# A change to a kernel

A Trainium2 kernel in Tile. Each change is traced through the code before it is run; then its result is given, and at the end why.

## The inputs

From the reference program:

~~~python
D_MODEL = 1024
BATCH = 1
SEQ = 256
DEPTH = 2
CHUNK = 64
Q_BLOCK = 128
ATTN_HEADS = 4
ATTN_WIDTH = D_MODEL // 2
ATTN_HEAD_DIM = ATTN_WIDTH // (2 * ATTN_HEADS)
POOL_WINDOWS = (2, 4, 8, 16)
POOL_GROUPS = len(POOL_WINDOWS)
POOL_WIDTH = D_MODEL // 4
POOL_GROUP_DIM = POOL_WIDTH // POOL_GROUPS
LRU_WIDTH = D_MODEL // 4
LRU_BLOCKS = 4
LRU_BLOCK_DIM = LRU_WIDTH // LRU_BLOCKS
LRU_C = 8.0
CONV_WIDTH = 4
MIX_WIDTH = ATTN_WIDTH + POOL_WIDTH + LRU_WIDTH
IN_WIDTH = 3 * ATTN_WIDTH + POOL_WIDTH + 2 * LRU_WIDTH
IN_SPLITS = (ATTN_WIDTH, 2 * ATTN_WIDTH, 3 * ATTN_WIDTH,
             3 * ATTN_WIDTH + POOL_WIDTH, 3 * ATTN_WIDTH + POOL_WIDTH + LRU_WIDTH)
D_FF = ((8 * D_MODEL // 3 + 127) // 128) * 128
N_EXPERTS = 8
TOP_K = 2
MOE_BLOCK = 256
LN_EPS = 1e-5
HEAD_NORM_EPS = 1e-5
kernel_name = 'hybrid_diffattn_pool_rglru_moe_deepnorm'
~~~

The reference program's inputs, by name, type and shape:

~~~text
x: float32 [1, 256, 1024]
w_in: float32 [2, 1024, 2304]
w_out: float32 [2, 1024, 1024]
attn_lambda: float32 [2, 4, 64]
attn_subln_g: float32 [2, 128]
pool_w: float32 [2, 4, 64, 64]
pool_scale: float32 [2, 256]
conv_w: float32 [2, 4, 256]
conv_b: float32 [2, 256]
lru_wa: float32 [2, 4, 64, 64]
lru_ba: float32 [2, 256]
lru_wi: float32 [2, 4, 64, 64]
lru_bi: float32 [2, 256]
lru_lambda: float32 [2, 256]
ln1_g: float32 [2, 1024]
ln1_b: float32 [2, 1024]
ln2_g: float32 [2, 1024]
ln2_b: float32 [2, 1024]
ffn_w_gate: float32 [1, 1024, 2816]
ffn_w_up: float32 [1, 1024, 2816]
ffn_w_down: float32 [1, 2816, 1024]
router_w: float32 [1, 1024, 8]
moe_w_gate: float32 [1, 8, 1024, 2816]
moe_w_up: float32 [1, 8, 1024, 2816]
moe_w_down: float32 [1, 8, 2816, 1024]
~~~

## The kernel

This version passes the check below.

~~~python
import math
from contextlib import ExitStack, nullcontext
import concourse.bass as bass
from concourse import mybir
from concourse._compat import with_exitstack
from concourse.masks import make_identity
F32 = mybir.dt.float32
F32R = mybir.dt.float32r
I32 = mybir.dt.int32
AF = mybir.ActivationFunctionType
ALU = mybir.AluOpType
AX = mybir.AxisListType
PSUM = bass.MemoryType.PSUM
P = 128
T = 256
NT = T // P
D = 1024
KD = D // P
DEPTH = 2
HEADS = 4
HD = 64
ATT = 512
LRU_C = 8.0
DFF = 2816
NE = 8
LN_EPS = 1e-5
HEAD_EPS = 1e-5
ALPHA = (2.0 * DEPTH) ** 0.25
NEG = -1.0e30
FC = 512
RAW_BUFS = 7
MORE_BUFS = 4
SPLIT_BUFS = 6
def bcast_rows(ap, offset, n):
    return bass.AP(tensor=ap.tensor, offset=ap.offset + offset, ap=[[0, P], [1, n]])
@with_exitstack
def trunk(ctx, tc, x, w_in, w_out, col_params, row_params, block_params,
          ln1_g, ln1_b, ln2_g, ln2_b, ffn_w_gate, ffn_w_up, ffn_w_down,
          router_w, moe_w_gate, moe_w_up, moe_w_down, out):
    nc = tc.nc
    vec, act, gp, pe = nc.vector, nc.scalar, nc.gpsimd, nc.tensor
    const = ctx.enter_context(tc.tile_pool(name="const", bufs=1))
    rawp = ctx.enter_context(tc.tile_pool(name="rawp", bufs=RAW_BUFS))
    hip = ctx.enter_context(tc.tile_pool(name="hip", bufs=SPLIT_BUFS))
    lop = ctx.enter_context(tc.tile_pool(name="lop", bufs=SPLIT_BUFS))
    dense = ctx.enter_context(ExitStack())
    mid = dense.enter_context(tc.tile_pool(name="mid", bufs=1))
    accp = dense.enter_context(tc.tile_pool(name="accp", bufs=4, space=PSUM))
    mmp = dense.enter_context(tc.tile_pool(name="mmp", bufs=3, space=PSUM))
    tpp = dense.enter_context(tc.tile_pool(name="tpp", bufs=1, space=PSUM))
    rings = [rawp] * RAW_BUFS
    taken = [0]
    def raw_tile(shape):
        pool = rings[taken[0] % len(rings)]
        taken[0] += 1
        raw = pool.tile(shape, F32, tag="raw", name="raw")
        return raw
    def weight(src, halves=False):
        _, na, nb = src.shape
        raw = raw_tile([P, na, nb])
        for s in (slice(0, na // 2), slice(na // 2, na)) if halves else (slice(0, na),):
            nc.sync.dma_start(raw[:, s, :], src[:, s, :])
        parts = []
        for a0 in range(0, na, na // 2):
            s = slice(a0, a0 + na // 2)
            hi = hip.tile([P, na // 2, nb], F32R, tag="hi", name="hi")
            act.copy(hi, raw[:, s, :])
            lo = lop.tile([P, na // 2, nb], F32R, tag="lo", name="lo")
            vec.tensor_sub(lo, raw[:, s, :], hi.bitcast(F32))
            parts += [(hi[:, i, :], lo[:, i, :]) for i in range(na // 2)]
        return parts
    def part(w, s):
        return w[0][:, s], w[1][:, s]
    def cols(w, c0, n):
        return w[:, c0:c0 + n].rearrange("(k p) n -> p k n", p=P)
    def rows(w, k0, n):
        return w[k0 * P:(k0 + n) * P, :].rearrange("(k p) n -> p k n", p=P)
    def split_to(hi, lo, src):
        act.copy(hi, src)
        vec.tensor_sub(lo, src, hi.bitcast(F32))
    def after(instruction):
        return tc.issue_after(instruction.ins) if instruction is not None else nullcontext()
    def mm3(ps, lhs, rhs, first, last):
        (lh, ll), (rh, rl) = lhs, rhs
        pe.matmul(ps, lh, rh, start=first, stop=False)
        pe.matmul(ps, ll, rh, start=False, stop=False)
        return pe.matmul(ps, lh, rl, start=False, stop=last)
    x_nat = const.tile([P, NT, D], F32, tag="x_nat", name="x_nat")
    ident = const.tile([P, P], F32, tag="ident", name="ident")
    make_identity(nc, ident)
    NPAR = 36
    base = {nm: 16 + 4 * i for i, nm in enumerate(("conv_b", "ba", "bi", "lam", "psc"))}
    par = mid.tile([P, NPAR], F32, tag="par", name="par")
    negl = mid.tile([P, DEPTH], F32, tag="negl", name="negl")
    clam = mid.tile([P, 4], F32, tag="clam", name="clam")
    gsub = mid.tile([P, DEPTH, P], F32, tag="gsub", name="gsub")
    rt_raw = const.tile([P, KD, NE], F32, tag="rt_raw", name="rt_raw")
    cnt = mid.tile([P, 2, T], F32, tag="cnt", name="cnt")
    bd = mid.tile([P, 3, DEPTH, 2, P], F32, tag="bd", name="bd")
    def pcol(nm, l, h):
        c = base[nm] + 2 * l + h
        return par[:, c:c + 1]
    def conv_col(l, j, h):
        c = (l * 4 + j) * 2 + h
        return par[:, c:c + 1]
    expo = const.tile([P, 8], F32, tag="expo", name="expo")
    gp.memset(expo, -0.5)
    def rsqrt(dst, src, scale, eps, n):
        gp.tensor_scalar(dst, src, float(scale), float(eps), op0=ALU.mult, op1=ALU.add)
        gp.tensor_tensor(dst, dst, expo[:, :n], op=ALU.pow)
    def layer_norm(ln, xs, dst, g_t, b_t, t):
        st = ln.tile([P, 2, 6], F32, tag="st", name="st", bufs=2)
        for n in range(2):
            vec.bn_stats(st[:, n, :], xs[:, n * 512:(n + 1) * 512])
        mv = ln.tile([P, 2], F32, tag="mv", name="mv", bufs=2)
        vec.bn_aggr(mv, st.rearrange("p a b -> p (a b)"))
        rs = ln.tile([P, 1], F32, tag="rs", name="rs", bufs=2)
        rsqrt(rs, mv[:, 1:2], 1.0, LN_EPS, 1)
        for n in range(2):
            s = slice(n * 512, (n + 1) * 512)
            vec.scalar_tensor_tensor(dst[:, s], xs[:, s], mv[:, 0:1], g_t[:, s], op0=ALU.subtract, op1=ALU.mult)
            vec.scalar_tensor_tensor(dst[:, s], dst[:, s], rs, b_t[:, s], op0=ALU.mult, op1=ALU.add)
    def transposed_split(tpp, src, hi, lo, t):
        for h in range(2):
            tp = tpp.tile([P, 4, P], F32, tag="tp", name="tp")
            for k in range(4):
                pe.transpose(tp[:, k, :], src[:, (4 * h + k) * P:(4 * h + k + 1) * P], ident)
            s = (slice(None), slice(4 * h, 4 * h + 4), slice(t * P, (t + 1) * P))
            split_to(hi[s], lo[s], tp)
    def gb(g, b, l):
        g_b = raw_tile([P, 2, D])
        nc.sync.dma_start(g_b[:, 0, :], bcast_rows(g, l * D, D))
        nc.sync.dma_start(g_b[:, 1, :], bcast_rows(b, l * D, D))
        return g_b[:, 0, :], g_b[:, 1, :]
    def new_xT():
        return (mid.tile([P, KD, T], F32R, tag="xh", name="xh"), mid.tile([P, KD, T], F32R, tag="xl", name="xl"))
    def project(src, c0):
        w = weight(cols(src, c0, 256))
        ps = mmp.tile([P, 2, T], F32, tag="mm", name="mm")
        for c in range(2):
            s = slice(c * P, (c + 1) * P)
            for k in range(KD):
                mm3(ps[:, c, :], part(w[k], s), (xT[0][:, k, :], xT[1][:, k, :]), k == 0, k == KD - 1)
        return ps
    def project_rows(ps, w, t):
        tok = slice(t * P, (t + 1) * P)
        for k in range(KD):
            mm3(ps, (xT[0][:, k, tok], xT[1][:, k, tok]), w[k], k == 0, k == KD - 1)
    def tmp(i, shape, name):
        tile = mid.tile(shape, F32, tag="t%d" % i, name=name)
        return tile
    few = mid.tile([P, 16], F32, tag="few", name="few")
    gp.iota(few, pattern=[[1, 16]], base=1, channel_multiplier=0, allow_small_or_imprecise_dtypes=True)
    vec.reciprocal(few, few)
    for g, w in enumerate((2, 4, 8, 16)):
        s = slice((g % 2) * 64, (g % 2) * 64 + 64)
        gp.memset(cnt[s, g // 2, :], 1.0 / w)
        gp.tensor_copy(cnt[s, g // 2, 0:w], few[s, 0:w])
    par_rows = mid.tile([NPAR, P], F32, tag="t2", name="par_rows")
    lv = mid.tile([P, DEPTH, 2, 2, HD], F32, tag="pT", name="lv")
    gp.memset(bd, 0.0)
    gp.dma_start(par_rows, col_params)
    def load_params():
        for j in range(2):
            s = slice(j * 64, (j + 1) * 64)
            nc.sync.dma_start(bd[s, :, :, :, s].rearrange("c n l h d -> c (n l h) d"),
                              block_params.rearrange("n l (h j) c d -> j c (n l h) d", j=2)[j])
        n = DEPTH * 4 * HD
        nc.sync.dma_start(lv.rearrange("p l a b d -> p (l a b d)"), bcast_rows(row_params, 0, n))
        nc.sync.dma_start(gsub.rearrange("p l d -> p (l d)"), bcast_rows(row_params, n, DEPTH * P))
        nc.sync.dma_start(rt_raw, router_w.rearrange("o (k p) e -> p (o k) e", p=P))
    def params():
        tp = tpp.tile([P, 4, P], F32, tag="tp", name="tp")
        pe.transpose(tp[:, 0, 0:NPAR], par_rows, ident[0:NPAR, 0:NPAR])
        vec.tensor_copy(par, tp[:, 0, 0:NPAR])
        lamc = par[:, base["lam"]:base["lam"] + 4]
        sp = {k: mid.tile([P, 4], F32, tag="sp" + k, name="sp" + k) for k in "atsqp"}
        act.activation(sp["a"], lamc, AF.Abs)
        act.activation(sp["t"], sp["a"], AF.Exp, scale=-1.0)
        vec.tensor_scalar_add(sp["s"], sp["t"], 2.0)
        vec.reciprocal(sp["s"], sp["s"])
        vec.tensor_mul(sp["s"], sp["s"], sp["t"])
        vec.tensor_mul(sp["q"], sp["s"], sp["s"])
        vec.tensor_scalar_mul(sp["p"], sp["q"], 1.0 / 17)
        for n in (15, 13, 11, 9, 7, 5, 3):
            vec.scalar_tensor_tensor(sp["p"], sp["p"], 1.0 / n, sp["q"], op0=ALU.add, op1=ALU.mult)
        vec.scalar_tensor_tensor(sp["p"], sp["p"], 1.0, sp["s"], op0=ALU.add, op1=ALU.mult)
        vec.tensor_scalar(sp["t"], lamc, -1.0, 0.0, op0=ALU.mult, op1=ALU.max)
        vec.scalar_tensor_tensor(sp["p"], sp["p"], 2.0, sp["t"], op0=ALU.mult, op1=ALU.add)
        vec.tensor_scalar_mul(clam, sp["p"], -LRU_C)
    def row_forms():
        lvp = mid.tile([P, DEPTH, 2, HD], F32, tag="lvp", name="lvp")
        vec.tensor_mul(lvp, lv[:, :, :, 0, :], lv[:, :, :, 1, :])
        lvs = mid.tile([P, DEPTH, 2], F32, tag="lvs", name="lvs")
        vec.reduce_sum(lvs, lvp, axis=AX.X)
        lve = mid.tile([P, DEPTH, 2], F32, tag="lve", name="lve")
        act.activation(lve, lvs, AF.Exp)
        for l in range(DEPTH):
            lam_init = 0.8 - 0.6 * math.exp(-0.3 * l)
            vec.scalar_tensor_tensor(negl[:, l:l + 1], lve[:, l, 1:2], -lam_init, lve[:, l, 0:1],
                                     op0=ALU.add, op1=ALU.subtract)
            vec.tensor_scalar_mul(gsub[:, l, :], gsub[:, l, :], 1.0 - lam_init)
    def acc_banks():
        return [[accp.tile([P, 512], F32, tag="acc", name="acc") for n in range(2)] for t in range(NT)]
    def rows_times(pa, t, lhs, w, first, last):
        tok = slice(t * P, (t + 1) * P)
        for n in range(2):
            s = slice(n * 512, (n + 1) * 512)
            for k in range(2):
                mm = mm3(pa[t][n], (lhs[0][:, k, tok], lhs[1][:, k, tok]), part(w[k], s), first and k == 0, last and k == 1)
        return mm
    def residual_norm(pa, g_t, b_t, xs, t):
        for n in range(2):
            s = slice(n * 512, (n + 1) * 512)
            vec.scalar_tensor_tensor(xs[:, t, s], x_nat[:, t, s], ALPHA, pa[t][n], op0=ALU.mult, op1=ALU.add)
        layer_norm(const, xs[:, t, :], x_nat[:, t, :], g_t, b_t, t)
    def mixer(l, mixT, then):
        v = mid.tile([P, NT, ATT], F32, tag="v", name="v")
        if l == 0:
            nc.sync.dma_start(x_nat[:, 0, :], x[0:P, :])
        w = [weight(cols(w_in[l], 2 * ATT, 256), l == 0)]
        if l == 0:
            nc.sync.dma_start(x_nat[:, 1, :], x[P:2 * P, :])
            for t in range(NT):
                transposed_split(tpp, x_nat[:, t, :], xT[0], xT[1], t)
        w += [weight(cols(w_in[l], 2 * ATT + 256, 256))]
        for t in range(NT):
            ps = mmp.tile([P, 2, 256], F32, tag="mm", name="mm")
            for c in range(2):
                project_rows(ps[:, c, :], w[c], t)
            act.copy(v[:, t, :], ps.rearrange("p a b -> p (a b)"))
            if l == 0 and t == 0:
                params()
        ps = project(w_in[l], 1792)
        xr = tmp(0, [P, 2, 3 + T], "xr")
        gp.memset(xr[:, :, 0:3], 0.0)
        act.copy(xr[:, :, 3:], ps)
        qT = mid.tile([P, HEADS, T], F32, tag="qT", name="qT")
        kT = mid.tile([P, HEADS, T], F32, tag="kT", name="kT")
        def qk(dst, c0, c):
            act.copy(dst[:, 2 * c:2 * c + 2, :], project(w_in[l], c0 + 256 * c))
        qk(qT, 0, 0)
        if l == 0:
            load_params()
        qk(kT, ATT, 0)
        if l == 0:
            row_forms()
        xc = tmp(1, [P, 2, T], "xc")
        for h in range(2):
            vec.tensor_scalar(xc[:, h, :], xr[:, h, 0:T], conv_col(l, 0, h), pcol("conv_b", l, h),
                              op0=ALU.mult, op1=ALU.add)
            for j in range(1, 4):
                vec.scalar_tensor_tensor(xc[:, h, :], xr[:, h, j:j + T], conv_col(l, j, h), xc[:, h, :],
                                         op0=ALU.mult, op1=ALU.add)
        gates = {}
        for n, nm, b in ((1, "wa", "ba"), (2, "wi", "bi")):
            pg = mmp.tile([P, 2, T], F32, tag="mm", name="mm")
            for h in range(2):
                pe.matmul(pg[:, h, :], bd[:, n, l, h, :], xc[:, h, :], start=True, stop=True)
            gt = tmp(n + 1, [P, 2, T], "gate_" + nm)
            for h in range(2):
                act.activation(gt[:, h, :], pg[:, h, :], AF.Sigmoid, bias=pcol(b, l, h))
            gates[nm] = gt
        av = tmp(4, [P, 2, T], "av")
        th = tmp(0, [P, 2, T], "th")
        for h in range(2):
            c_ = clam[:, 2 * l + h:2 * l + h + 1]
            act.activation(av[:, h, :], gates["wa"][:, h, :], AF.Exp, scale=c_)
            act.activation(th[:, h, :], gates["wa"][:, h, :], AF.Tanh, scale=c_)
        a2 = tmp(5, [P, 2, T], "a2")
        vec.tensor_mul(a2, av, av)
        vec.scalar_tensor_tensor(a2, a2, 1.0, th, op0=ALU.add, op1=ALU.mult)
        act.activation(a2, a2, AF.Sqrt, scale=-1.0)
        vec.tensor_mul(gates["wi"], gates["wi"], xc)
        vec.tensor_mul(a2, a2, gates["wi"])
        hs = tmp(2, [P, 2, T], "hs")
        for h in range(2):
            vec.tensor_tensor_scan(hs[:, h, :], av[:, h, :], a2[:, h, :], 0.0, op0=ALU.mult, op1=ALU.add)
        ps = project(w_in[l], 2048)
        xg = tmp(0, [P, 2, T], "xg")
        act.copy(xg, ps)
        gl = tmp(1, [P, 2, T], "gl")
        vec.tensor_mul(gl, xg, xg)
        vec.tensor_scalar(gl, gl, 0.044715, 1.0, op0=ALU.mult, op1=ALU.add)
        vec.tensor_mul(gl, gl, xg)
        act.activation(gl, gl, AF.Tanh, scale=math.sqrt(2.0 / math.pi))
        vec.scalar_tensor_tensor(gl, gl, 1.0, xg, op0=ALU.add, op1=ALU.mult)
        vec.scalar_tensor_tensor(gl, gl, 0.5, hs, op0=ALU.mult, op1=ALU.mult)
        split_to(mixT[0][:, 6:8, :], mixT[1][:, 6:8, :], gl)
        qk(qT, 0, 1)
        qk(kT, ATT, 1)
        probs = []
        for b in range(NT):
            ke = (b + 1) * P
            hpb = 512 // ke
            tok = slice(b * P, (b + 1) * P)
            sc = []
            for h0 in range(0, HEADS, hpb):
                for m in range(2):
                    pt = mmp.tile([P, hpb, ke], F32, tag="mm", name="sc")
                    r = slice(m * HD, (m + 1) * HD)
                    for j in range(hpb):
                        pe.matmul(pt[:, j, :], qT[r, h0 + j, tok], kT[r, h0 + j, 0:ke], start=True, stop=True)
                    sc.append((h0, m, pt))
            nm = mid.tile([P, 2, HEADS], F32, tag="nm", name="nm")
            rs = mid.tile([P, 2, HEADS], F32, tag="rs%d" % b, name="rs_")
            pr = mid.tile([P, 2, HEADS, ke], F32, tag="pr%d" % b, name="pr")
            for h0, m, pt in sc:
                hs_ = slice(h0, h0 + hpb)
                vec.memset(pt[0:64, :, ke - 64:ke], NEG)
                vec.tensor_reduce(nm[:, m, hs_], pt, axis=AX.X, op=ALU.max)
                vec.tensor_scalar_mul(nm[:, m, hs_], nm[:, m, hs_], -(HD ** -0.5))
                for j in range(hpb):
                    act.activation(pr[:, m, h0 + j, :], pt[:, j, :], AF.Exp, bias=nm[:, m, h0 + j:h0 + j + 1],
                                   scale=HD ** -0.5, accum_out=rs[:, m, h0 + j:h0 + j + 1])
            ratio = mid.tile([P, HEADS], F32, tag="ratio", name="ratio")
            vec.reciprocal(ratio, rs[:, 1, :])
            vec.scalar_tensor_tensor(ratio, ratio, negl[:, l:l + 1], rs[:, 0, :], op0=ALU.mult, op1=ALU.mult)
            vec.reciprocal(rs[:, 0, :], rs[:, 0, :])
            for h in range(HEADS):
                vec.scalar_tensor_tensor(pr[:, 0, h, :], pr[:, 1, h, :], ratio[:, h:h + 1], pr[:, 0, h, :],
                                         op0=ALU.mult, op1=ALU.add)
            probs.append((pr, rs))
        ps = project(w_in[l], 1536)
        PAD = 16
        L = PAD + T
        up = tmp(6, [P, 2, L], "up")
        gp.memset(up[:, :, 0:PAD], 0.0)
        act.copy(up[:, :, PAD:], ps)
        s2 = tmp(0, [P, 2, L], "s2")
        s4 = tmp(1, [P, 2, L], "s4")
        s8 = tmp(3, [P, L], "s8")
        s16 = tmp(4, [P, L], "s16")
        vec.tensor_add(s2[:, :, 1:L], up[:, :, 1:L], up[:, :, 0:L - 1])
        vec.tensor_add(s4[:, :, 3:L], s2[:, :, 3:L], s2[:, :, 1:L - 2])
        vec.tensor_add(s8[:, 7:L], s4[:, 1, 7:L], s4[:, 1, 3:L - 4])
        vec.tensor_add(s16[:, 15:L], s8[:, 15:L], s8[:, 7:L - 8])
        pm = tmp(5, [P, 2, T], "pm")
        vec.tensor_mul(pm[0:64, 0, :], s2[0:64, 0, PAD:], cnt[0:64, 0, :])
        vec.tensor_mul(pm[64:, 0, :], s4[64:, 0, PAD:], cnt[64:, 0, :])
        vec.tensor_mul(pm[0:64, 1, :], s8[0:64, PAD:], cnt[0:64, 1, :])
        vec.tensor_mul(pm[64:, 1, :], s16[64:, PAD:], cnt[64:, 1, :])
        vec.tensor_sub(pm, pm, up[:, :, PAD:])
        def values(b):
            pr, rs = probs[b]
            pT = mid.tile([P, NT, HEADS, P], F32, tag="pT", name="pT")
            for kt in range(b + 1):
                tp = tpp.tile([P, HEADS, P], F32, tag="tp", name="tp")
                for h in range(HEADS):
                    pe.transpose(tp[:, h, :], pr[:, 0, h, kt * P:(kt + 1) * P], ident)
                act.copy(pT[:, kt, :, :], tp)
            po = mmp.tile([P, HEADS, P], F32, tag="mm", name="mm")
            for h in range(HEADS):
                for kt in range(b + 1):
                    pe.matmul(po[:, h, :], pT[:, kt, h, :], v[:, kt, h * P:(h + 1) * P], start=(kt == 0), stop=(kt == b))
            yo = tmp(b, [P, HEADS, P], "yo")
            sq = tmp(2, [P, P], "sq")
            ms = mid.tile([P, HEADS], F32, tag="ms%d" % b, name="ms")
            for h in range(HEADS):
                act.activation(sq, po[:, h, :], AF.Square, scale=rs[:, 0, h:h + 1], accum_out=ms[:, h:h + 1])
            rr = mid.tile([P, HEADS], F32, tag="rr%d" % b, name="rr")
            rsqrt(rr, ms, 1.0 / (2 * HD), HEAD_EPS, HEADS)
            vec.tensor_mul(rr, rr, rs[:, 0, :])
            for h in range(HEADS):
                vec.scalar_tensor_tensor(yo[:, h, :], po[:, h, :], rr[:, h:h + 1], gsub[:, l, :],
                                         op0=ALU.mult, op1=ALU.mult)
            return yo
        def turn_heads(b, yo):
            tok = slice(b * P, (b + 1) * P)
            tp = tpp.tile([P, HEADS, P], F32, tag="tp", name="tp")
            for h in range(HEADS):
                pe.transpose(tp[:, h, :], yo[:, h, :], ident)
            split_to(mixT[0][:, 0:4, tok], mixT[1][:, 0:4, tok], tp)
        def pool_linear():
            pg = mmp.tile([P, 2, T], F32, tag="mm", name="mm")
            for h in range(2):
                pe.matmul(pg[:, h, :], bd[:, 0, l, h, :], pm[:, h, :], start=True, stop=True)
            for h in range(2):
                act.activation(mixT[0][:, 4 + h, :], pg[:, h, :], AF.Copy, scale=pcol("psc", l, h))
                vec.scalar_tensor_tensor(mixT[1][:, 4 + h, :], pg[:, h, :], pcol("psc", l, h),
                                         mixT[0][:, 4 + h, :].bitcast(F32), op0=ALU.mult, op1=ALU.subtract)
        pa = acc_banks()
        lhs = lambda k0: [m[:, k0:k0 + 2, :] for m in mixT]
        yo0 = values(0)
        w = weight(rows(w_out[l], 6, 2))
        for t in range(NT):
            rows_times(pa, t, lhs(6), w, True, False)
        yo1 = values(1)
        turn_heads(0, yo0)
        pool_linear()
        g_t, b_t = gb(ln1_g, ln1_b, l)
        xs = mid.tile([P, NT, D], F32, tag="pr1", name="xs")
        blocks = (0, 2, 4)
        ws = [weight(rows(w_out[l], k0, 2)) for k0 in blocks]
        mm = None
        for t in range(NT):
            for k0, w in zip(blocks, ws):
                with after(mm if t > 0 and k0 == blocks[0] else None):
                    mm = rows_times(pa, t, lhs(k0), w, False, k0 == blocks[-1])
                if t == 0 and k0 == 2:
                    turn_heads(1, yo1)
            residual_norm(pa, g_t, b_t, xs, t)
            then(t)
    def dense_ffn(then):
        NCH = DFF // 256
        hTs = {}
        def hT_tile(j):
            ht = mid.tile([P, 2, 2, T], F32R, tag=("qT", "kT", "v", "pT")[j % 4], name="hT")
            hTs[j] = (ht[:, 0, :, :], ht[:, 1, :, :])
            return hTs[j]
        def up_part(j):
            pg = project(ffn_w_gate[0], 256 * j)
            sg = tmp(j % 2, [P, 2, T], "sg")
            act.activation(sg, pg, AF.Silu)
            pu = project(ffn_w_up[0], 256 * j)
            vec.tensor_mul(sg, pu, sg)
            split_to(*hT_tile(j), sg)
        def rows_part():
            piece = lambda i: (ffn_w_gate, ffn_w_up)[i % 2][0]
            ws = [weight(cols(piece(i), 256 * (i // 2), 256)) for i in range(3)]
            ps = {}
            for t in range(NT):
                for j in range(2):
                    ps[t, j] = mmp.tile([P, 2, 256], F32, tag="mm", name="mm")
                for i in range(3):
                    project_rows(ps[t, i // 2][:, i % 2, :], ws[i], t)
                rows_h(t, 0, ps[t, 0])
            w = weight(cols(piece(3), 256, 256))
            for t in range(NT):
                project_rows(ps[t, 1][:, 1, :], w, t)
                rows_h(t, 1, ps[t, 1])
        def rows_h(t, j, ps):
            hT = hT_tile(j) if t == 0 else hTs[j]
            sg = tmp(2 + 2 * j + t, [P, 2, P], "sg")
            act.activation(sg, ps[:, 0, :].rearrange("p (a b) -> p a b", a=2), AF.Silu)
            vec.tensor_mul(sg, ps[:, 1, :].rearrange("p (a b) -> p a b", a=2), sg)
            tp = tpp.tile([P, 2, P], F32, tag="tp", name="tp")
            for k in range(2):
                pe.transpose(tp[:, k, :], sg[:, k, :], ident)
            tok = slice(t * P, (t + 1) * P)
            split_to(hT[0][:, :, tok], hT[1][:, :, tok], tp)
        rows_part()
        pa = acc_banks()
        for j in range(2, NCH):
            up_part(j)
            if j < NCH - 1:
                w = weight(rows(ffn_w_down[0], 2 * (j - 2), 2))
                for t in range(NT):
                    rows_times(pa, t, hTs[j - 2], w, j == 2, False)
        g_t, b_t = gb(ln2_g, ln2_b, 0)
        xs = mid.tile([P, NT, D], F32, tag="pr1", name="xs")
        js = range(NCH - 3, NCH)
        ws = [weight(rows(ffn_w_down[0], 2 * j, 2)) for j in js]
        mm = None
        for t in range(NT):
            for j, w in zip(js, ws):
                with after(mm if t > 0 and j == js[0] else None):
                    mm = rows_times(pa, t, hTs[j], w, False, j == NCH - 1)
            residual_norm(pa, g_t, b_t, xs, t)
            then(t)
    def mix_tile():
        return (mid.tile([P, KD, T], F32R, tag="mixh", name="mixh"), mid.tile([P, KD, T], F32R, tag="mixl", name="mixl"))
    xT = new_xT()
    mixT = mix_tile()
    xT_next = []
    def turn_next(t):
        if t == 0:
            xT_next.extend(new_xT())
        transposed_split(tpp, x_nat[:, t, :], *xT_next, t)
    mixer(0, mixT, turn_next)
    xT, xT_next = tuple(xT_next), []
    dense_ffn(turn_next)
    xT = tuple(xT_next)
    mixT = mix_tile()
    R = lambda nm, shape, dt=F32: mid.tile(shape, dt, tag="r_" + nm, name="r_" + nm)
    ltri = R("ltri", [P, NE, NE])
    gp.memset(ltri, 1.0)
    gp.affine_select(ltri, ltri, pattern=[[1, NE], [-1, NE]], compare_op=ALU.is_gt, fill=0.0, base=0, channel_multiplier=0)
    before = R("before", [P, P])
    gp.memset(before, 1.0)
    gp.affine_select(before, before, pattern=[[1, P]], compare_op=ALU.is_gt, fill=0.0, base=0, channel_multiplier=-1)
    ones = R("ones", [P, P])
    gp.memset(ones, 1.0)
    lg = R("lg", [P, NT, NE])
    sel = R("sel", [P, NT, NE])
    place = const.tile([P, NT, NE], F32, tag="place", name="place")
    pp = []
    def route(t):
        xr_ = mid.tile([P, KD, P], F32, tag=("xh", "xl")[t], name="xr_")
        for h in range(2):
            tp = tpp.tile([P, 4, P], F32, tag="tp", name="tp")
            for k in range(4):
                pe.transpose(tp[:, k, :], x_nat[:, t, (4 * h + k) * P:(4 * h + k + 1) * P], ident)
            act.copy(xr_[:, 4 * h:4 * h + 4, :], tp)
        pl = mmp.tile([P, NE], F32, tag="mm", name="mm")
        for k in range(KD):
            pe.matmul(pl, xr_[:, k, :], rt_raw[:, k, :], start=(k == 0), stop=(k == KD - 1))
        vec.tensor_copy(lg[:, t, :], pl)
        le = lg[:, t, :, None].to_broadcast([P, NE, NE])
        lj = lg[:, t, None, :].to_broadcast([P, NE, NE])
        c1 = R("c1", [P, NE, NE])
        c2 = R("c2", [P, NE, NE])
        rank = R("rank", [P, NE])
        vec.tensor_tensor(c1, lj, le, op=ALU.is_gt)
        vec.tensor_tensor(c2, lj, le, op=ALU.is_equal)
        vec.tensor_mul(c2, c2, ltri)
        vec.tensor_add(c1, c1, c2)
        vec.reduce_sum(rank, c1, axis=AX.X)
        vec.tensor_scalar(sel[:, t, :], rank, 2.0, None, op0=ALU.is_lt)
        p_ = mmp.tile([P, NE], F32, tag="mm", name="mm")
        if t > 0:
            pe.matmul(p_, ones, sel[:, 0, :], start=True, stop=False)
        pe.matmul(p_, before, sel[:, t, :], start=(t == 0), stop=True)
        vec.scalar_tensor_tensor(place[:, t, :], p_, 1.0, sel[:, t, :], op0=ALU.add, op1=ALU.mult)
    mixer(1, mixT, route)
    pc = mmp.tile([P, NE], F32, tag="mm", name="mm")
    for t in range(NT):
        pe.matmul(pc, ones, sel[:, t, :], start=(t == 0), stop=(t == NT - 1))
    count = const.tile([P, NE + 1], I32, tag="count", name="count")
    vec.tensor_copy(count[:, 0:NE], pc)
    cmax = R("cmax", [P, 1])
    vec.tensor_reduce(cmax, pc, axis=AX.X, op=ALU.max)
    vec.tensor_copy(count[:, NE:NE + 1], cmax)
    gate = const.tile([P, NT, NE], F32, tag="gate", name="gate")
    nmx = R("nmx", [P, NT])
    vec.tensor_reduce(nmx, lg, axis=AX.X, op=ALU.max, negate=True)
    for t in range(NT):
        act.activation(gate[:, t, :], lg[:, t, :], AF.Exp, bias=nmx[:, t:t + 1])
    vec.tensor_mul(gate, gate, sel)
    den = R("den", [P, NT])
    vec.reduce_sum(den, gate, axis=AX.X)
    vec.reciprocal(den, den)
    vec.tensor_mul(gate, gate, den[:, :, None].to_broadcast([P, NT, NE]))
    dense.close()
    moe = ctx.enter_context(ExitStack())
    psA = moe.enter_context(tc.tile_pool(name="psA", bufs=4, space=PSUM))
    psB = moe.enter_context(tc.tile_pool(name="psB", bufs=2, space=PSUM))
    psC = moe.enter_context(tc.tile_pool(name="psC", bufs=1, space=PSUM))
    psD = moe.enter_context(tc.tile_pool(name="psD", bufs=1, space=PSUM))
    more = moe.enter_context(tc.tile_pool(name="more", bufs=MORE_BUFS))
    rings += [more] * MORE_BUFS
    taken[0] = 0
    mo = moe.enter_context(tc.tile_pool(name="mo", bufs=1))
    slots = mo.tile([P, P], F32, tag="slots", name="slots")
    gp.iota(slots, pattern=[[1, P]], base=1, channel_multiplier=0, allow_small_or_imprecise_dtypes=True)
    xn = (mo.tile([P, NT, D], F32R, tag="xnh", name="xnh"), mo.tile([P, NT, D], F32R, tag="xnl", name="xnl"))
    for t in range(NT):
        split_to(xn[0][:, t, :], xn[1][:, t, :], x_nat[:, t, :])
    acc = x_nat
    act.activation(acc, x_nat, AF.Copy, scale=ALPHA)
    def places(place_cols):
        O = mo.tile([P, NT, 2, P], F32R, tag="O", name="O", bufs=2)
        OT = mo.tile([P, 2, NT, P], F32R, tag="OT", name="OT", bufs=2)
        tp = psC.tile([P, 2, NT, P], F32, tag="tp", name="tp")
        for j in range(2):
            for t in range(NT):
                vec.tensor_scalar(O[:, t, j, :], slots, place_cols[:, t, j:j + 1], None, op0=ALU.is_equal)
                pe.transpose(tp[:, j, t, :], O[:, t, j, :].bitcast(F32), ident)
        act.copy(OT, tp)
        return O, OT
    def gather(O):
        xg = (mo.tile([P, KD, 2, P], F32R, tag="xgh", name="xgh"), mo.tile([P, KD, 2, P], F32R, tag="xgl", name="xgl"))
        for k in range(0, KD, 2):
            for i in range(2):
                ps = psD.tile([P, 2, 2, P], F32, tag="sg", name="ps_g")
                for j in range(2):
                    for t in range(NT):
                        pe.matmul(ps[:, j, :, :], xn[i][:, t, (k + j) * P:(k + j + 1) * P], O[:, t, :, :],
                                  start=(t == 0), stop=(t == NT - 1))
                act.copy(xg[i][:, k:k + 2, :, :], ps)
        return xg
    chunks = [(f, min(FC, DFF - f)) for f in range(0, DFF, FC)]
    def expert_weights(e):
        return [w[0][bass.ds(e, 1), :, :].rearrange("e a b -> (e a) b") for w in (moe_w_gate, moe_w_up, moe_w_down)]
    def up_part(ws, xg, j, f, n, between=None):
        pg = psA.tile([P, FC], F32, tag="gu", name="pg")
        pu = psA.tile([P, FC], F32, tag="gu", name="pu")
        kn = 2048 // n
        for k0 in range(0, KD, kn):
            if k0 + kn == KD and between is not None:
                between()
            for ps, w_ in ((pg, ws[0]), (pu, ws[1])):
                w = weight(cols(w_[k0 * P:(k0 + kn) * P, :], f, n))
                for h in range(0, kn, kn // 2):
                    ks = range(h, h + kn // 2)
                    for k in ks:
                        for i in range(2):
                            pe.matmul(ps[:, :n], xg[i][:, k0 + k, j, :], w[k][0], start=(k0 + k + i == 0), stop=False)
                    for k in ks:
                        pe.matmul(ps[:, :n], xg[0][:, k0 + k, j, :], w[k][1], start=False, stop=(k0 + k == KD - 1))
        return pg, pu
    def glu(pg, pu, n):
        sg = mo.tile([P, FC], F32, tag="sg", name="sg", bufs=2)
        act.activation(sg[:, :n], pg[:, :n], AF.Silu)
        vec.tensor_mul(sg[:, :n], pu[:, :n], sg[:, :n])
        return sg
    def turn(f, n, hh):
        nk = n // P
        tp = psC.tile([P, 4, P], F32, tag="tp", name="tp_h")
        for k in range(nk):
            pe.transpose(tp[:, k, :], hh[:, k * P:(k + 1) * P], ident)
        hT = (mo.tile([P, 4, P], F32R, tag="hTh", name="hTh", bufs=2),
              mo.tile([P, 4, P], F32R, tag="hTl", name="hTl", bufs=2))
        split_to(hT[0][:, :nk, :], hT[1][:, :nk, :], tp[:, :nk, :])
        return hT
    def down_part(ws, py, f, n, hT):
        nk = n // P
        for k0 in range(0, nk, 2):
            w = weight(rows(ws[2], f // P + k0, 2))
            for k in range(2):
                first, last = f + k0 + k == 0, f + (k0 + k + 1) * P == DFF
                halves = [(py[nn], slice(nn * 512, (nn + 1) * 512)) for nn in range(2)]
                for i in range(2):
                    for ps, s in halves:
                        pe.matmul(ps, hT[i][:, k0 + k, :], w[k][0][:, s], start=(first and i == 0), stop=False)
                for ps, s in halves:
                    pe.matmul(ps, hT[0][:, k0 + k, :], w[k][1][:, s], start=False, stop=last)
    def y_banks():
        return [psB.tile([P, 512], F32, tag="y", name="py") for n in range(2)]
    def combine(onehot, gate_cols, py):
        yh = mo.tile([P, D], F32R, tag="yh", name="yh")
        yl = mo.tile([P, D], F32R, tag="yl", name="yl")
        for n in range(2):
            s = slice(n * 512, (n + 1) * 512)
            split_to(yh[:, s], yl[:, s], py[n])
        for t in range(NT):
            for n in range(2):
                s = slice(n * 512, (n + 1) * 512)
                ps = psD.tile([P, 512], F32, tag="sg", name="ps_c")
                pe.matmul(ps, onehot[:, t, :], yh[:, s], start=True, stop=False)
                pe.matmul(ps, onehot[:, t, :], yl[:, s], start=False, stop=True)
                vec.scalar_tensor_tensor(acc[:, t, s], ps, gate_cols[:, t, :], acc[:, t, s], op0=ALU.mult, op1=ALU.add)
    pairs = {}
    def pair(e):
        if e % 2 == 0 and e < NE:
            O, OT = places(place[:, :, e:e + 2])
            pairs[e // 2] = gather(O), OT
    pair(0)
    steps = [(e, f, n) for e in range(NE) for f, n in chunks]
    prev = None
    turned = []
    for step in steps + [None]:
        now = prev
        between = lambda: turned.append(turn(*now[1:]))
        if step is not None:
            e, f, n = step
            pgu = up_part(expert_weights(e), pairs[e // 2][0], e % 2, f, n, between if now else None)
            if f + n == DFF:
                pair(e + 1)
        else:
            between()
        if now is not None:
            e1, f1, n1, _ = now
            if f1 == 0:
                py = y_banks()
            down_part(expert_weights(e1), py, f1, n1, turned.pop())
            if f1 + n1 == DFF:
                combine(pairs[e1 // 2][1][:, e1 % 2, :, :], gate[:, :, e1:e1 + 1], py)
        if step is not None:
            prev = (e, f, n, glu(*pgu, n))
    most = nc.values_load(count[0:1, NE:NE + 1], min_val=0, max_val=T)
    with tc.If(most > P):
        vec.tensor_scalar_add(slots, slots, float(P))
        with tc.For_i(0, NE, 1) as e:
            pg_e = mo.tile([P, 2, NT, 2], F32, tag="pg_e", name="pg_e")
            for j in range(2):
                vec.tensor_copy(pg_e[:, 0, :, j:j + 1], place[:, :, bass.ds(e, 1)])
                vec.tensor_copy(pg_e[:, 1, :, j:j + 1], gate[:, :, bass.ds(e, 1)])
            O, OT = places(pg_e[:, 0, :, :])
            xg = gather(O)
            ws = expert_weights(e)
            py = y_banks()
            for f, n in chunks:
                down_part(ws, py, f, n, turn(f, n, glu(*up_part(ws, xg, 0, f, n), n)))
            combine(OT[:, 0, :, :], pg_e[:, 1, :, 0:1], py)
    g_t, b_t = gb(ln2_g, ln2_b, 1)
    for t in range(NT):
        layer_norm(const, acc[:, t, :], acc[:, t, :], g_t, b_t, t)
        nc.sync.dma_start(out[t * P:(t + 1) * P, :], acc[:, t, :])
_INS = ['x', 'w_in', 'w_out', 'col_params', 'row_params', 'block_params', 'ln1_g', 'ln1_b', 'ln2_g', 'ln2_b',
        'ffn_w_gate', 'ffn_w_up', 'ffn_w_down', 'router_w', 'moe_w_gate', 'moe_w_up', 'moe_w_down']
def kernel(**inputs):
    import numpy as _np
    import concourse.bacc as _bacc
    import concourse.tile as _tile
    from concourse.bass_utils import run_bass_kernel_spmd as _run
    nc = _bacc.Bacc("TRN2", target_bir_lowering=False, num_devices=1)
    inputs = {k: _np.asarray(v) for k, v in inputs.items()}
    inputs['col_params'] = _np.concatenate([inputs[k].reshape(-1, P) for k in (
        'conv_w', 'conv_b', 'lru_ba', 'lru_bi', 'lru_lambda', 'pool_scale')])
    inputs['row_params'] = _np.concatenate([inputs[k].reshape(-1) for k in ('attn_lambda', 'attn_subln_g')])
    inputs['block_params'] = _np.stack([inputs[k] for k in ('pool_w', 'lru_wa', 'lru_wi')])
    arrays, args = {}, []
    for name in _INS:
        a = _np.ascontiguousarray(inputs[name])
        arrays[f"in_{name}_dram"] = a
        h = nc.dram_tensor(f"in_{name}_dram", a.shape, mybir.dt.from_np(a.dtype), kind="ExternalInput").ap()
        args.append(h.rearrange("b s d -> (b s) d") if name == 'x' else h)
    o = nc.dram_tensor("out_0_dram", (1, T, D), F32, kind="ExternalOutput").ap()
    args.append(o.rearrange("b s d -> (b s) d"))
    with _tile.TileContext(nc, schedule_with_timeline_sim=True) as tc:
        trunk(tc, *args)
    r = _run(nc, [arrays], core_ids=[0])
    return r.results[0]["out_0_dram"]
~~~

## The check

Each version is built for the chip and then run in the instruction-level simulator with its race detector on. The run must end, and the outputs must be finite and agree with the reference within bounds. A version can fail by a data race, a semaphore race, a deadlock, NaN or inf, wrong values, a read of memory that it has not written, or a refusal by the build. The simulator fills memory that was never written with NaN and refuses most reads of bytes that still belong to an earlier tile. Tile gives a tile its slot at its first write; tiles of one tag take their slots in the order in which the code first writes them, while other ready work may be reordered; a deadlock over slots is found when the kernel is built.

## Change 1, to the kernel above

~~~diff
--- before.py
+++ after.py
@@ -50,9 +50,10 @@
     tpp = dense.enter_context(tc.tile_pool(name="tpp", bufs=1, space=PSUM))
     rings = [rawp] * RAW_BUFS
     taken = [0]
-    def raw_tile(shape):
-        pool = rings[taken[0] % len(rings)]
-        taken[0] += 1
+    def raw_tile(shape, pool=None):
+        if pool is None:
+            pool = rings[taken[0] % len(rings)]
+            taken[0] += 1
         raw = pool.tile(shape, F32, tag="raw", name="raw")
         return raw
     def weight(src, halves=False):
@@ -108,10 +109,11 @@
     def rsqrt(dst, src, scale, eps, n):
         gp.tensor_scalar(dst, src, float(scale), float(eps), op0=ALU.mult, op1=ALU.add)
         gp.tensor_tensor(dst, dst, expo[:, :n], op=ALU.pow)
-    def layer_norm(ln, xs, dst, g_t, b_t, t):
-        st = ln.tile([P, 2, 6], F32, tag="st", name="st", bufs=2)
-        for n in range(2):
-            vec.bn_stats(st[:, n, :], xs[:, n * 512:(n + 1) * 512])
+    def layer_norm(ln, xs, dst, g_t, b_t, st=None):
+        if st is None:
+            st = ln.tile([P, 2, 6], F32, tag="st", name="st", bufs=2)
+            for n in range(2):
+                vec.bn_stats(st[:, n, :], xs[:, n * 512:(n + 1) * 512])
         mv = ln.tile([P, 2], F32, tag="mv", name="mv", bufs=2)
         vec.bn_aggr(mv, st.rearrange("p a b -> p (a b)"))
         rs = ln.tile([P, 1], F32, tag="rs", name="rs", bufs=2)
@@ -127,8 +129,8 @@
                 pe.transpose(tp[:, k, :], src[:, (4 * h + k) * P:(4 * h + k + 1) * P], ident)
             s = (slice(None), slice(4 * h, 4 * h + 4), slice(t * P, (t + 1) * P))
             split_to(hi[s], lo[s], tp)
-    def gb(g, b, l):
-        g_b = raw_tile([P, 2, D])
+    def gb(g, b, l, pool=None):
+        g_b = raw_tile([P, 2, D], pool)
         nc.sync.dma_start(g_b[:, 0, :], bcast_rows(g, l * D, D))
         nc.sync.dma_start(g_b[:, 1, :], bcast_rows(b, l * D, D))
         return g_b[:, 0, :], g_b[:, 1, :]
@@ -213,7 +215,7 @@
         for n in range(2):
             s = slice(n * 512, (n + 1) * 512)
             vec.scalar_tensor_tensor(xs[:, t, s], x_nat[:, t, s], ALPHA, pa[t][n], op0=ALU.mult, op1=ALU.add)
-        layer_norm(const, xs[:, t, :], x_nat[:, t, :], g_t, b_t, t)
+        layer_norm(const, xs[:, t, :], x_nat[:, t, :], g_t, b_t)
     def mixer(l, mixT, then):
         v = mid.tile([P, NT, ATT], F32, tag="v", name="v")
         if l == 0:
@@ -615,22 +617,39 @@
                         pe.matmul(ps, hT[i][:, k0 + k, :], w[k][0][:, s], start=(first and i == 0), stop=False)
                 for ps, s in halves:
                     pe.matmul(ps, hT[0][:, k0 + k, :], w[k][1][:, s], start=False, stop=last)
+    def last_down_part(ws, py, f, hT):
+        raw = raw_tile([P, 2, D])
+        for nn in range(2):
+            s = slice(nn * 512, (nn + 1) * 512)
+            nc.sync.dma_start(raw[:, :, s], rows(ws[2], f // P, 2)[:, :, s])
+        for nn in range(2):
+            s = slice(nn * 512, (nn + 1) * 512)
+            hi = hip.tile([P, 2, 512], F32R, tag="hi", name="hi")
+            lo = lop.tile([P, 2, 512], F32R, tag="lo", name="lo")
+            split_to(hi, lo, raw[:, :, s])
+            for k in range(2):
+                mm3(py[nn], (hT[0][:, k, :], hT[1][:, k, :]), (hi[:, k, :], lo[:, k, :]), False, k == 1)
     def y_banks():
         return [psB.tile([P, 512], F32, tag="y", name="py") for n in range(2)]
-    def combine(onehot, gate_cols, py):
+    def combine(onehot, gate_cols, py, stats=None):
         yh = mo.tile([P, D], F32R, tag="yh", name="yh")
         yl = mo.tile([P, D], F32R, tag="yl", name="yl")
-        for n in range(2):
-            s = slice(n * 512, (n + 1) * 512)
-            split_to(yh[:, s], yl[:, s], py[n])
-        for t in range(NT):
+        if stats is None:
             for n in range(2):
                 s = slice(n * 512, (n + 1) * 512)
-                ps = psD.tile([P, 512], F32, tag="sg", name="ps_c")
-                pe.matmul(ps, onehot[:, t, :], yh[:, s], start=True, stop=False)
-                pe.matmul(ps, onehot[:, t, :], yl[:, s], start=False, stop=True)
-                vec.scalar_tensor_tensor(acc[:, t, s], ps, gate_cols[:, t, :], acc[:, t, s], op0=ALU.mult, op1=ALU.add)
+                split_to(yh[:, s], yl[:, s], py[n])
+        for t, n in [(t, n) for t in range(NT) for n in range(2)] if stats is None else [(t, n) for n in range(2) for t in range(NT)]:
+            s = slice(n * 512, (n + 1) * 512)
+            if stats is not None and t == 0:
+                split_to(yh[:, s], yl[:, s], py[n])
+            ps = (psD if stats is None else psA).tile([P, 512], F32, tag="sg" if stats is None else "gu", name="ps_c")
+            pe.matmul(ps, onehot[:, t, :], yh[:, s], start=True, stop=False)
+            pe.matmul(ps, onehot[:, t, :], yl[:, s], start=False, stop=True)
+            vec.scalar_tensor_tensor(acc[:, t, s], ps, gate_cols[:, t, :], acc[:, t, s], op0=ALU.mult, op1=ALU.add)
+            if stats is not None:
+                vec.bn_stats(stats[:, t, n, :], acc[:, t, s])
     pairs = {}
+    stats = mo.tile([P, NT, 2, 6], F32, tag="stats", name="stats")
     def pair(e):
         if e % 2 == 0 and e < NE:
             O, OT = places(place[:, :, e:e + 2])
@@ -653,13 +672,18 @@
             e1, f1, n1, _ = now
             if f1 == 0:
                 py = y_banks()
-            down_part(expert_weights(e1), py, f1, n1, turned.pop())
+            if step is None:
+                last_down_part(expert_weights(e1), py, f1, turned.pop())
+                g_t, b_t = gb(ln2_g, ln2_b, 1, more)
+            else:
+                down_part(expert_weights(e1), py, f1, n1, turned.pop())
             if f1 + n1 == DFF:
-                combine(pairs[e1 // 2][1][:, e1 % 2, :, :], gate[:, :, e1:e1 + 1], py)
+                combine(pairs[e1 // 2][1][:, e1 % 2, :, :], gate[:, :, e1:e1 + 1], py, None if step else stats)
         if step is not None:
             prev = (e, f, n, glu(*pgu, n))
     most = nc.values_load(count[0:1, NE:NE + 1], min_val=0, max_val=T)
     with tc.If(most > P):
+        rings[:] = [rawp] * RAW_BUFS
         vec.tensor_scalar_add(slots, slots, float(P))
         with tc.For_i(0, NE, 1) as e:
             pg_e = mo.tile([P, 2, NT, 2], F32, tag="pg_e", name="pg_e")
@@ -673,10 +697,14 @@
             for f, n in chunks:
                 down_part(ws, py, f, n, turn(f, n, glu(*up_part(ws, xg, 0, f, n), n)))
             combine(OT[:, 0, :, :], pg_e[:, 1, :, 0:1], py)
-    g_t, b_t = gb(ln2_g, ln2_b, 1)
+        for t in range(NT):
+            for n in range(2):
+                vec.bn_stats(stats[:, t, n, :], acc[:, t, n * 512:(n + 1) * 512])
     for t in range(NT):
-        layer_norm(const, acc[:, t, :], acc[:, t, :], g_t, b_t, t)
-        nc.sync.dma_start(out[t * P:(t + 1) * P, :], acc[:, t, :])
+        layer_norm(const, acc[:, t, :], acc[:, t, :], g_t, b_t, stats[:, t, :, :])
+        for n in range(1 + t):
+            w = D // (1 + t)
+            (nc.sync, nc.scalar)[n].dma_start(out[t * P:(t + 1) * P, n * w:(n + 1) * w], acc[:, t, n * w:(n + 1) * w])
 _INS = ['x', 'w_in', 'w_out', 'col_params', 'row_params', 'block_params', 'ln1_g', 'ln1_b', 'ln2_g', 'ln2_b',
         'ffn_w_gate', 'ffn_w_up', 'ffn_w_down', 'router_w', 'moe_w_gate', 'moe_w_up', 'moe_w_down']
 def kernel(**inputs):
~~~

### Trace

1. Hunks in order.
 - `raw_tile` gains `pool=None`; with a pool given, `taken[0]` does not advance. Tag "raw", pools `rawp` (7) and `more` (4).
 - `layer_norm` loses `t` and gains `st=None`; with `st` given, the two `bn_stats` are skipped.
 - `gb` passes a pool to `raw_tile`.
 - `residual_norm` drops the argument `t`.
 - `last_down_part` is new: one raw tile, two DMAs by column half, tags "hi"/"lo" with shape [P, 2, 512], six matmuls into each `py[nn]`.
 - `combine` gains `stats`; in that case the loop is n-outer, PSUM comes from psA/"gu", and `bn_stats` is added.
 - A `stats` tile of [P, 2, 2, 6] is added in `mo`.
 - The last step calls `last_down_part` and loads `gb` into `more`.
 - `rings[:]` is narrowed to `rawp` inside the If, and `bn_stats` is redone at the end of the If.
 - Tail: `layer_norm` takes the statistics; the second token tile's output goes out by two queues.

2. Call signatures. `layer_norm` is called in `residual_norm` with five arguments, so `st` is None and a tile is made as before; it is called at the tail with six. No call keeps the old trailing `t`, which would have been taken for `st`. The mixer and dense FFN call `gb` with three arguments, so `pool` is None and the ring path runs. Closed by `if pool is None:`.

3. Last step by hand. `chunks` is 512 five times and then (2560, 256). The final loop trip has `step` None and `now` = (7, 2560, 256, sg). `between()` turns the chunk, so hT slots k = 0, 1 are filled (`nk` = 2). In `last_down_part`, `f // P` = 20 and `rows(ws[2], 20, 2)` covers rows 2560 to 2815, exactly the end of DFF. The raw tile is [P, 2, 1024]; each DMA moves [P, 2, 512], and both halves are written before the matching `split_to(hi, lo, raw[:, :, s])` reads them. Is any hT column unwritten? Only k = 0, 1 are read, and both were written through `hT[0][:, :nk, :]`.

4. Arithmetic of the new block. The old form added hT_hi·w_hi, hT_lo·w_hi and hT_hi·w_lo. `mm3(py[nn], (hT[0], hT[1]), (hi, lo), False, k == 1)` issues lh·rh, ll·rh and lh·rl: the same three products for k = 0, 1. `first` is False, so `start` stays False and the sums add to those of chunks 0 to 4, whose group began at `f1 == 0`. The Trainium skill's PSUM page says a matmul without the first flag accumulates where the written bit is set, and one output must fit one bank. `py[nn]` is one [P, 512] fp32 bank, and all its columns were written from chunk 0 on. The last matmul has `stop` True at k = 1, once per bank. No value differs.

5. Operand shapes for the "hi"/"lo" ring. Earlier tiles are [P, 4, 256] or [P, 1, 1024], 4096 bytes per partition; [P, 2, 512] is also 4096. Two tiles per tag are taken out of six, in the code order hi then lo for each half, and their readers are the matmuls that follow directly. No wait can run backwards: `py` already holds its banks and the hT tile exists.

6. Raw slots. `last_down_part` takes the next ring entry of eleven. `gb(ln2_g, ln2_b, 1, more)` takes a fifth-or-later tile of tag "raw" in `more`, out of the ring's round. Can it wait for ever? Its slot frees when an earlier weight in `more` has been split by ACT and VectorE, and those instructions do not depend on the parameters. The load is traced after the down weights, so those are not behind it in code order. Does a later request collide with it? `g_b` is held until the tail, leaving three slots in `more`, but inside the If `rings[:] = [rawp] * RAW_BUFS` sends every weight to `rawp`. The assignment changes the same list object that `raw_tile` reads. With seven entries, `taken[0] % 7` still always names `rawp`. So no loop-body tile needs the held slot.

7. The mode switch: `None if step else stats`. `step` is a non-empty tuple in every ordinary trip, so `combine` of experts 0 to 6 gets None; only the last gets `stats`, for expert 7, where `f1 + n1` = 2816. The call inside the dynamic loop omits it and gets None.

8. New combine order, by hand: (t, n) runs (0,0), (1,0), (0,1), (1,1). At (0,0) `split_to(yh[:, 0:512], ...)` runs, then two matmuls read that half; (1,0) reuses it. At (0,1) the second half is split before its reads. Every half is written before use. In the other mode both halves are split first, as before, and the t-outer order is kept.

9. PSUM for it: `psA` tag "gu", four slots, [P, 512] against FC = 512, one bank each. The last `pg`, `pu` are read by `glu` in the preceding trip, before the turn, so four `ps_c` tiles find slots as readers end. Bank total is 4 + 2 + 1 (tag "tp" is 2·2·128 fp32 = one bank) + 1 = 8, unchanged. Each `ps_c` has `start=True` on its first matmul, so old bits in the bank do no harm. The vector read takes one PSUM tensor, with `acc` in SBUF.

10. Statistics. `bn_stats(stats[:, t, n, :], acc[:, t, s])` follows the final update of that half. This is a same-engine read after write, which the Trainium skill's VectorE page says needs a semaphore rather than the drain; both accesses are tile accesses, so Tile tracks the dependency and orders it. All four (t, n) pairs are visited, so the 24 fp32 per partition are fully written when the If is not taken. If it is taken, `combine` changes `acc`, and the two loops after the For, still inside the If, rewrite all four. Can stale statistics survive? Only if the recompute lay outside that block or before the For; its indentation puts it after the For and within the If. `stats[:, t, :, :]` rearranged to 12 contiguous elements matches the old `st`.

11. Space in bytes per partition, rounding each tile to 32:
 - const: 8192 + 512 + 256 + 32 + 64 + 64 + 64 + 128 + 64 + 64 = 9440.
 - rawp 57344, hip 24576, lop 24576, more 32768.
 - mo before: 512 + 16384 + 4096 + 4096 + 16384 + 4096 + 8192 + 8192 + 32 = 61984; `stats` adds 96.
 - Total: 210784, against about 208 KiB. It fits with about 2000 to spare.

12. Tail. t = 0: one piece, w = 1024, on sync. t = 1: two pieces, w = 512, on sync and scalar, covering 0:512 and 512:1024. The outputs are disjoint. Both issuers are hardware-descriptor queues for plain copies, and each DMA depends on the normalised `acc`. Normalising in place reads each half before overwriting it, and the mean no longer needs `xs` once `stats` exists. `g_t`, `b_t` are bound in the last trip before their use, and no later assignment intervenes.

13. Weighing. No fault was met in slots, accumulation flags, shapes, ordering or space. The riskiest new access is the parameter tile held in `more` across the conditional loop; it is closed by `rings[:] = [rawp] * RAW_BUFS`. The next riskiest is the statistics after the optional block, closed by the recompute inside the If. The forecast is that the version passes.

Verdict before the run: it passes the check (chance of passing: 92 in 100).

### Result

The version passed the check.

## Why change 1 passed

A near version deadlocked:

~~~text
DeadlockException: Deadlock detected!
Tile raw_11262 (needed by I-11177, BassTileConditionalBlock from kernel.py::684) is waiting for a slot of tag 'raw' (without tag= or offset=, a tile's tag is its name) of pool 'rawp' (bufs=7); only 1 of that tag's slots is held (by raw_11134), but this control-flow block can't start until as many are free as its body uses.
If the tiles on a line above must be live at the same time, raise bufs= for their tag or give some of them another tag.
  line 728, in kernel: with _tile.TileContext(nc) as tc:
~~~

From that version to this one:

~~~diff
--- before.py
+++ after.py
@@ -51,7 +51,8 @@
     rings = [rawp] * RAW_BUFS
     taken = [0]
-    def raw_tile(shape):
-        pool = rings[taken[0] % len(rings)]
-        taken[0] += 1
+    def raw_tile(shape, pool=None):
+        if pool is None:
+            pool = rings[taken[0] % len(rings)]
+            taken[0] += 1
         raw = pool.tile(shape, F32, tag="raw", name="raw")
         return raw
@@ -129,6 +130,6 @@
             s = (slice(None), slice(4 * h, 4 * h + 4), slice(t * P, (t + 1) * P))
             split_to(hi[s], lo[s], tp)
-    def gb(g, b, l):
-        g_b = raw_tile([P, 2, D])
+    def gb(g, b, l, pool=None):
+        g_b = raw_tile([P, 2, D], pool)
         nc.sync.dma_start(g_b[:, 0, :], bcast_rows(g, l * D, D))
         nc.sync.dma_start(g_b[:, 1, :], bcast_rows(b, l * D, D))
@@ -674,5 +675,5 @@
             if step is None:
                 last_down_part(expert_weights(e1), py, f1, turned.pop())
-                g_t, b_t = gb(ln2_g, ln2_b, 1)
+                g_t, b_t = gb(ln2_g, ln2_b, 1, more)
             else:
                 down_part(expert_weights(e1), py, f1, n1, turned.pop())
@@ -726,5 +727,5 @@
     o = nc.dram_tensor("out_0_dram", (1, T, D), F32, kind="ExternalOutput").ap()
     args.append(o.rearrange("b s d -> (b s) d"))
-    with _tile.TileContext(nc) as tc:
+    with _tile.TileContext(nc, schedule_with_timeline_sim=True) as tc:
         trunk(tc, *args)
     r = _run(nc, [arrays], core_ids=[0])
~~~

The riskiest point is the slot of the parameter tile. `gb` for the last layer norm is now loaded before `with tc.If(most > P):` and read after it, so its raw slot stays held across the conditional block. The rule comes from the message: a "control-flow block can't start until as many are free as its body uses".

In the body, `rings[:] = [rawp] * RAW_BUFS` sends every weight to `rawp`. One expert's six chunks ask for more than seven weights, so the body uses all seven slots.

The near version called `gb(ln2_g, ln2_b, 1)`, which drew its tile from the ring. The message shows tag 'raw' of pool 'rawp' (bufs=7) with one slot held, by raw_11134. That tile is the parameter pair, the only raw tile that outlives the block. `taken[0]` restarts at 0 for the ring of eleven; one expert draws 22 up and gate weights and 11 down weights, so eight experts draw 264, and 264 % 11 = 0 names `rawp` for the near version's `gb`. The `TileContext` line also differs, but it does not choose a tile's pool. Six free slots cannot meet a demand for seven, and the holder is released only after the block.

The passing call is `gb(ln2_g, ln2_b, 1, more)`. With a pool given, `raw_tile` takes the slot from `more`, which the body never uses. Both lines are needed: `rings[:]` keeps the body out of `more`, and the argument keeps the parameters out of `rawp`. The near version failed in the build, so no program of it exists.

The trace in hindsight. The forecast was right, and step 6 decided it: `g_b` sits in `more` while the body draws only on `rawp`. Step 13 takes the tile's place in `more` as given and credits `rings[:] = [rawp] * RAW_BUFS` with closing the risk; the near version had that same line, which the diff leaves unchanged, and deadlocked, so the argument `more` is the other half. Step 6 never states that this block needs all seven `raw` slots of `rawp` free before it starts; the message supplies this.

Step 5 is false in "Earlier tiles are [P, 4, 256] or [P, 1, 1024]": 512-wide chunks give kn = 4, so `weight` also makes [P, 2, 512]. All are 4096 bytes, so its finding stands. The recounted space total, 210784 bytes of about 208 KiB, agrees. The pass settles the slot doubt, which the build decides. Whether the run took the conditional block is not shown, so the recompute of the statistics inside it rests on the reading of step 10; a chip is not run.

To carry over. When a tile is loaded before a Tile conditional block and read after it, check which pool holds its slot and whether the block's body needs every slot of that tag in that pool.
